# A change to a kernel

A Trainium2 kernel in Tile. Each change is traced through the code before it is run; then its result is given, and at the end why.

## The inputs

From the reference program:

~~~python
D_MODEL = 1024
BATCH = 1
SEQ = 1024
DEPTH = 1
D_MIX = D_MODEL
POOL_WINDOWS = (2, 4, 8, 16)
POOL_GROUPS = len(POOL_WINDOWS)
POOL_CH = 64
POOL_WIDTH = POOL_GROUPS * POOL_CH
MAX_WIN = max(POOL_WINDOWS)
HGRN_WIDTH = D_MIX - POOL_WIDTH
HGRN_HEAD_DIM = 128
HGRN_HEADS = HGRN_WIDTH // HGRN_HEAD_DIM
CHUNK = 64
D_FF = 4 * D_MODEL
RMS_EPS = 1e-5
IN_WIDTH = POOL_WIDTH + 4 * HGRN_WIDTH
kernel_name = "hymba_pool_hgrn2_hybrid"
_drawn_inputs = setup_inputs
def setup_inputs(seed: int = 0) -> dict:
    key = jax.random.key(seed)
    ks = jax.random.split(key, 12)
    f32 = jnp.float32
    x = jax.random.normal(ks[0], (BATCH, SEQ, D_MODEL), f32)
    norm_mix_g = 1.0 + 0.05 * jax.random.normal(ks[1], (DEPTH, D_MODEL), f32)
    w_in = jax.random.normal(ks[2], (DEPTH, D_MODEL, IN_WIDTH), f32) * D_MODEL ** -0.5
    pool_w = jax.random.normal(ks[3], (DEPTH, POOL_GROUPS, POOL_CH, POOL_CH), f32) * POOL_CH ** -0.5
    pool_scale = 1.0 + 0.1 * jax.random.normal(ks[4], (DEPTH, POOL_WIDTH), f32)
    hgrn_lb_logits = 0.5 * jax.random.normal(ks[5], (DEPTH, HGRN_WIDTH), f32)
    hgrn_norm_g = 1.0 + 0.05 * jax.random.normal(ks[6], (DEPTH, HGRN_WIDTH), f32)
    w_out = jax.random.normal(ks[7], (DEPTH, D_MIX, D_MODEL), f32) * D_MIX ** -0.5
    norm_mlp_g = 1.0 + 0.05 * jax.random.normal(ks[8], (DEPTH, D_MODEL), f32)
    w_up = jax.random.normal(ks[9], (DEPTH, D_MODEL, D_FF), f32) * D_MODEL ** -0.5
    w_down = jax.random.normal(ks[10], (DEPTH, D_FF, D_MODEL), f32) * D_FF ** -0.5
    final_norm_g = 1.0 + 0.05 * jax.random.normal(ks[11], (D_MODEL,), f32)
    return {"x": x, "norm_mix_g": norm_mix_g, "w_in": w_in, "pool_w": pool_w,
            "pool_scale": pool_scale, "hgrn_lb_logits": hgrn_lb_logits,
            "hgrn_norm_g": hgrn_norm_g, "w_out": w_out, "norm_mlp_g": norm_mlp_g,
            "w_up": w_up, "w_down": w_down, "final_norm_g": final_norm_g}
def setup_inputs(seed=0):
    import zlib
    import numpy as np
    out = dict(_drawn_inputs(seed))
    spreads = {}
    factors = {}
    for name, (base, spread) in spreads.items():
        noise = np.random.default_rng([zlib.crc32(name.encode()), seed]).standard_normal(out[name].shape)
        drawn = base * np.exp(spread * noise) if base else spread * noise
        out[name] = __import__('jax').numpy.asarray(drawn.astype(out[name].dtype))
    for name, factor in factors.items():
        out[name] = (out[name] * factor).astype(out[name].dtype)
    return out
~~~

## The kernel

This version passes the check below.

~~~python
from contextlib import ExitStack
import numpy as np
import concourse.bass as bass
import concourse.tile as tile
from concourse import mybir
from concourse.masks import make_identity
from concourse._compat import with_exitstack
F32 = mybir.dt.float32
F32R = mybir.dt.float32r
BF16 = mybir.dt.bfloat16
U8 = mybir.dt.uint8
AF = mybir.ActivationFunctionType
ALU = mybir.AluOpType
P = 128
S = 1024
D = 1024
NT = S // P
KT = D // P
POOL_W = 256
HW = 768
NH = 6
D_FF = 4096
EPS = 1e-5
WINDOWS = (2, 4, 8, 16)
PAD = 16
MIXED_AT = 3
LAGS = {"start": 9, "near": (3, 0), "level": 4, "64": 2, "keys": 3, "updates": 2, "output": 4}
WARM_UP = 14
MIX_ORDER = (2, 3, 4, 5, 6, 0, 1, 7)
LEVELS = (1, 2, 4, 8, 16, 32)
FF_GROUP = 4
N_GROUPS = D_FF // (P * FF_GROUP)
def storage_tile(chunk):
    return chunk // 2 + chunk % 2 * (NT // 2)
def storage_rows():
    order = np.empty((NT, P), np.int64)
    for c in range(NT):
        chunk = np.arange(c * P, (c + 1) * P)
        order[storage_tile(c)] = chunk[::-1] if c % 2 else chunk
    return order.reshape(S)
@with_exitstack
def kernel_body(
    ctx: ExitStack,
    tc: tile.TileContext,
    x: bass.AP,
    x_t: bass.AP,
    norm_mix_g: bass.AP,
    w_in: bass.AP,
    pool_w: bass.AP,
    pool_scale: bass.AP,
    hgrn_lb_logits: bass.AP,
    hgrn_norm_g: bass.AP,
    w_out: bass.AP,
    norm_mlp_g: bass.AP,
    w_up: bass.AP,
    w_down: bass.AP,
    final_norm_g: bass.AP,
    masks_in: bass.AP,
    pool_const: bass.AP,
    out: bass.AP,
):
    nc = tc.nc
    pe, act, dve, pool = nc.tensor, nc.scalar, nc.vector, nc.gpsimd
    const = ctx.enter_context(tc.tile_pool(name="const", bufs=1))
    big = ctx.enter_context(tc.tile_pool(name="big", bufs=4))
    psd = ctx.enter_context(tc.tile_pool(name="psd", bufs=3, space=bass.MemoryType.PSUM))
    pss = ctx.enter_context(tc.tile_pool(name="pss", bufs=2, space=bass.MemoryType.PSUM))
    psm = ctx.enter_context(tc.tile_pool(name="psm", bufs=3, space=bass.MemoryType.PSUM))
    def dense_ps(name):
        return psd.tile([P, 512], F32, tag="dense", name=name)
    def score_ps(name):
        return pss.tile([P, 512], F32, tag="score", name=name)
    def misc_ps(name):
        return psm.tile([P, 512], F32, tag="misc", name=name)
    ident = const.tile([P, P], F32, name="ident")
    make_identity(nc, ident)
    dmask = const.tile([P, 32], U8, name="dmask")
    lmask = const.tile([P, len(LEVELS) * 2, NT // 2, 32], U8, name="lmask")
    ones = const.tile([P, 32], F32, name="ones")
    pconst = const.tile([P, 2, PAD + 1], F32, name="pconst")
    nhalf = const.tile([P, NT], F32, name="nhalf")
    pool.memset(nhalf, -0.5)
    junk = const.tile([P, 512], BF16, name="junk")
    g1 = const.tile([P, KT], F32, name="g1")
    pscale = const.tile([P, 2], F32, name="pscale")
    hg = const.tile([P, NH], F32, name="hg")
    lbl = const.tile([P, NH], F32, name="lbl")
    lb = const.tile([P, NH], F32, name="lb")
    om = const.tile([P, NH], F32, name="om")
    pw = const.tile([P, 2, P], F32, name="pw")
    def bcast_row(row, name):
        t = const.tile([P, D], F32, tag="gb", name=name)
        nc.sync.dma_start(t, row.partition_broadcast(P))
        return t
    def split(hi, lo, src):
        act.copy(hi, src)
        dve.tensor_tensor(out=lo, in0=src, in1=hi.bitcast(F32), op=ALU.subtract)
    def mm3(ps, lhs, rhs, start, stop):
        (lh, ll), (rh, rl) = lhs, rhs
        pe.matmul(ps, lh, rh, start=start, stop=False)
        pe.matmul(ps, lh, rl, start=False, stop=False)
        pe.matmul(ps, ll, rh, start=False, stop=stop)
    def rstd_of(ss, n, width, small, name):
        ms = small.tile([P, n], F32, tag="ms", name=f"ms_{name}")
        dve.tensor_scalar(ms, ss, 1.0 / width, EPS, op0=ALU.mult, op1=ALU.add)
        r = small.tile([P, n], F32, tag="rstd", name=f"rstd_{name}")
        pool.tensor_tensor(out=r, in0=ms, in1=nhalf[:, :n], op=ALU.pow)
        return r
    def transposed(src, hi, lo, col, name):
        for b in range(2):
            pt = misc_ps(f"pt_{name}_{b}")
            for j in range(4):
                pe.transpose(pt[:, j * P:(j + 1) * P], src[:, (4 * b + j) * P:(4 * b + j + 1) * P], ident)
            pv = pt.rearrange("p (j t) -> p j t", j=4)
            split(hi[:, 4 * b:4 * b + 4, col:col + P], lo[:, 4 * b:4 * b + 4, col:col + P], pv)
    def big_pair(name):
        return [
            tuple(big.tile([P, KT, 512], F32R, tag="big", name=f"{name}_{part}{h}") for part in ("hi", "lo"))
            for h in range(2)
        ]
    small = ctx.enter_context(tc.tile_pool(name="small", bufs=4))
    wring = {"raw": [], "split": [], "n": 0}
    wring["raw"] += [ctx.enter_context(tc.tile_pool(name="wraw", bufs=2))] * 2
    wring["split"] += [ctx.enter_context(tc.tile_pool(name="wsplit", bufs=4))] * 4
    def load_w(src, shape, name, queue=nc.sync):
        n = wring["n"]
        wring["n"] += 1
        raw = wring["raw"][n % len(wring["raw"])].tile([P, *shape], F32, tag="raw", name=f"raw_{name}")
        queue.dma_start(raw, src)
        pool_ = wring["split"][n % len(wring["split"])]
        hi = pool_.tile([P, *shape], F32R, tag="whi", name=f"whi_{name}")
        lo = pool_.tile([P, *shape], F32R, tag="wlo", name=f"wlo_{name}")
        split(hi, lo, raw)
        return hi, lo
    w_in_v = w_in[0].rearrange("(j p) c -> p j c", p=P)
    w_up_v = w_up[0].rearrange("(j p) c -> p j c", p=P)
    mixp = tc.alloc_tile_pool(name="mixp", bufs=NH, side="right")
    mix = [None] * KT
    with ExitStack() as pa:
        ha = pa.enter_context(tc.tile_pool(name="ha", bufs=2))
        HALF = S // 2
        V0 = POOL_W + 2 * HW
        def strided(t, offset, dims):
            ap = t[:, :] if len(t.shape) == 2 else t.rearrange("p a b -> p (a b)")
            return bass.AP(ap.tensor, ap.offset + offset, [ap.ap[0], *[list(d) for d in dims]])
        def queries(t, m):
            return strided(t, m, [(HALF - m, 2), (2 * m, HALF // (2 * m)), (1, m)])
        def keys(t, m):
            return strided(t, 0, [(HALF + m, 2), (2 * m, HALF // (2 * m)), (1, m)])
        def sibling(t, of_keys, m):
            n = HALF // m
            off, step = (1, n - 1) if of_keys else (0, n + 1)
            return strided(t, off, [(step, 2), (2, n // 2), (0, m)])
        def v_weights(pair):
            c0 = V0 + pair * 256
            return [load_w(w_in_v[:, 4 * b:4 * b + 4, c0:c0 + 256], [4, 256], f"v{pair}_{b}") for b in range(2)]
        warm = small.tile([P, 1], F32, tag="ss", name="warm")
        act.activation(warm, nhalf[:, :1], AF.Square)
        act.dma_start(g1, norm_mix_g)
        dve.memset(junk, 0.0)
        for i in range(WARM_UP):
            pe.matmul(score_ps(f"warm_{i}"), junk[:, :P], junk, start=True, stop=True)
        x_t_v = x_t.rearrange("(j p) t -> p j t", p=P)
        def load_xt(h, b, tag, bufs=2):
            t = ha.tile([P, 2, HALF], F32, tag=tag, name=f"xt_{h}_{b}", bufs=bufs)
            nc.sync.dma_start(t, x_t_v[:, 2 * b:2 * b + 2, h * HALF:(h + 1) * HALF])
            return t
        def load_rows(i):
            t = ha.tile([P, D], F32, tag=("T", "Kn")[i % 2], name=f"xn_{i}", bufs=1)
            nc.sync.dma_start(t, x[0, i * P:(i + 1) * P, :])
            return t
        scores = ha.tile([P, NT, P], F32, name="scores", tag="scores", bufs=1)
        hT = big_pair("hT")
        vts = {}
        pool.memset(pw, 0.0)
        pool.memset(scores, 0.0)
        rms_col = const.tile([P, NT], F32, name="rms_col")
        rms_row = const.tile([P, S], F32, tag="gb", name="rms_row")
        def split_xt(t, h, b):
            for e in range(2):
                j = 2 * b + e
                hi, lo = hT[h][0][:, j, :], hT[h][1][:, j, :]
                act.activation(hi, t[:, e, :], AF.Copy, scale=g1[:, j:j + 1])
                dve.scalar_tensor_tensor(
                    out=lo, in0=t[:, e, :], scalar=g1[:, j:j + 1], in1=hi.bitcast(F32), op0=ALU.mult, op1=ALU.subtract
                )
        def row_scales(h, tiles):
            ss = small.tile([P, 4], F32, tag="sso", name=f"ssx_{h}")
            for i, t in enumerate(tiles):
                squares = ha.tile([P, D], BF16, tag="pair", name=f"squares_{h}_{i}", bufs=3)
                act.activation(squares, t, AF.Square, accum_out=ss[:, i:i + 1])
            ms = small.tile([P, 4], F32, tag="ms", name=f"msx_{h}")
            dve.tensor_scalar(ms, ss, 1.0 / D, EPS, op0=ALU.mult, op1=ALU.add)
            r = rms_col[:, 4 * h:4 * h + 4]
            pool.tensor_tensor(out=r, in0=ms, in1=nhalf[:, :4], op=ALU.pow)
            rb = ha.tile([P, 4, P], F32, tag="pair", name=f"rb_{h}", bufs=3)
            dve.tensor_copy(rb, r[:, :, None].to_broadcast([P, 4, P]))
            pt = misc_ps(f"pt_rms_{h}")
            for i in range(4):
                pe.transpose(pt[:, i * P:(i + 1) * P], rb[:, i, :], ident)
            act.copy(rms_row[:, h * HALF:(h + 1) * HALF], pt)
        def finish(work):
            while True:
                try:
                    next(work)
                except StopIteration as end:
                    return end.value
        def dense_V(pair, ws, i):
            if i == 0:
                for hd in (2 * pair, 2 * pair + 1):
                    vts[hd] = ha.tile([P, NT, P], F32, tag="V", name=f"V_{hd}", bufs=3)
            ps = dense_ps(f"ps_v{pair}_{i}")
            for e in range(2):
                h, c = hT[(i + e) // 4], ((i + e) % 4) * P
                for j in range(KT):
                    w = ws[j // 4]
                    mm3(
                        ps[:, e * 256:(e + 1) * 256],
                        (h[0][:, j, c:c + P], h[1][:, j, c:c + P]),
                        (w[0][:, j % 4, :], w[1][:, j % 4, :]),
                        j == 0, j == KT - 1,
                    )
                    if j % 2:
                        yield
            return ps
        def scaled_V(pair, ps, i):
            for hd in range(2):
                for e in range(2):
                    act.activation(
                        vts[2 * pair + hd][:, i + e, :], ps[:, e * 256 + hd * P:e * 256 + (hd + 1) * P],
                        AF.Copy, scale=rms_col[:, i + e:i + e + 1],
                    )
        def col_tile(c0, name):
            return load_w(w_in_v[:, :, c0:c0 + P], [KT, P], name)
        def dense_T(dst, w, h, name):
            ps = dense_ps(f"ps_{name}_{h}")
            for j in range(KT):
                mm3(ps, (w[0][:, j, :], w[1][:, j, :]), (hT[h][0][:, j, :], hT[h][1][:, j, :]), j == 0, j == KT - 1)
                yield
            rv, pv = rms_row[:, h * HALF:(h + 1) * HALF], ps
            if len(dst.shape) == 3:
                rv, pv = rv.rearrange("p (c t) -> p c t", t=P), pv.rearrange("p (c t) -> p c t", t=P)
            dve.tensor_tensor(out=dst, in0=pv, in1=rv, op=ALU.mult)
            return ps
        def gated(t, w, h, name):
            sl = t[:, h * HALF:(h + 1) * HALF]
            ps = yield from dense_T(sl, w, h, name)
            act.activation(ps, sl, AF.Sigmoid)
            dve.tensor_tensor(out=sl, in0=ps, in1=sl, op=ALU.mult)
        def forget(f, k, w, h, hd):
            f, k = (t[:, h * HALF:(h + 1) * HALF] for t in (f, k))
            yield from dense_T(k, w, h, f"f{hd}")
            act.activation(f, k, AF.Sigmoid)
            act.activation(k, k, AF.Sigmoid, scale=-1.0)
            dve.tensor_scalar(k, k, om[:, hd:hd + 1], None, op0=ALU.mult)
            pool.tensor_scalar(f, f, om[:, hd:hd + 1], lb[:, hd:hd + 1], op0=ALU.mult, op1=ALU.add)
        def head_tiles(hd):
            return [ha.tile([P, S], F32, tag=tag, name=f"{tag}_{hd}") for tag in "QFK"]
        def gate_input(hd):
            return ha.tile([P, S], F32, tag="G", name=f"g_{hd}", bufs=1)
        def q_weights(hd):
            return col_tile(POOL_W + hd * P, f"q_{hd}")
        def f_weights(hd):
            return col_tile(POOL_W + HW + hd * P, f"f{hd}")
        xts, xns, w0 = {}, [], []
        for b, tag in enumerate("QQKK"):
            xts[0, b] = load_xt(0, b, tag)
            split_xt(xts[0, b], 0, b)
            if b < 2:
                c0 = V0
                w0.append(load_w(w_in_v[:, 4 * b:4 * b + 4, c0:c0 + 256], [4, 256], f"v0_{b}"))
        xns = [load_rows(i) for i in range(4)]
        wq = q_weights(0)
        for b, tag in enumerate("FFGS"):
            xts[1, b] = load_xt(1, b, tag, 2 if tag == "F" else 1)
            if b == 1:
                wf = f_weights(0)
            split_xt(xts[1, b], 1, b)
        xns += [load_rows(i) for i in range(4, NT)]
        pool.memset(ones, 1.0)
        mraw = ha.tile([P, len(LEVELS) * 2 + 1, 32], mybir.dt.int32, tag="Kn", name="mraw", bufs=1)
        nc.sync.dma_start(mraw, masks_in)
        nc.sync.dma_start(pconst, pool_const)
        nc.sync.dma_start(pscale, pool_scale)
        nc.sync.dma_start(hg, hgrn_norm_g)
        nc.sync.dma_start(lbl, hgrn_lb_logits)
        for k in range(2):
            for e in range(2):
                nc.sync.dma_start(pw[e * 64:(e + 1) * 64, k, e * 64:(e + 1) * 64], pool_w[0, 2 * k + e])
        for li in range(0, 2 * len(LEVELS), 2):
            act.copy(lmask[:, li:li + 2], mraw[:, li:li + 2, None, :].to_broadcast([P, 2, NT // 2, 32]))
        act.copy(dmask, mraw[:, 2 * len(LEVELS), :])
        mx = small.tile([P, NH], F32, tag="lbt", name="lb_shift")
        dve.tensor_tensor(out=mx, in0=lbl, in1=lbl, op=ALU.subtract)
        ex = small.tile([P, NH], F32, tag="lbt", name="lb_exp")
        act.activation(ex, mx, AF.Exp)
        rc = small.tile([P, NH], F32, tag="lbt", name="lb_rcp")
        dve.reciprocal(rc, ex)
        sm = small.tile([P, NH], F32, tag="lbt", name="lb_soft")
        dve.tensor_tensor(out=sm, in0=ex, in1=rc, op=ALU.mult)
        dve.tensor_tensor(out=lb, in0=sm, in1=sm, op=ALU.subtract)
        dve.tensor_scalar(om, lb, -1.0, 1.0, op0=ALU.mult, op1=ALU.add)
        q, f, k = head_tiles(0)
        for h in range(2):
            vps = [finish(dense_V(0, w0, i)) for i in (4 * h, 4 * h + 2)]
            row_scales(h, xns[4 * h:4 * h + 4])
            for e, ps in enumerate(vps):
                scaled_V(0, ps, 4 * h + 2 * e)
            finish(gated(q, wq, h, "q_0"))
            finish(forget(f, k, wf, h, 0))
        def column_sums(ps, terms, cols):
            for g in range(4):
                pe.matmul(ps[g * 32:(g + 1) * 32, cols], ones, terms[:, :, g, :], start=True, stop=True)
        def hgrn(hd, q, f, k, vt):
            sc = scores
            d0 = ha.tile([P, S], F32, tag="pair", name=f"d0_{hd}", bufs=3)
            dve.tensor_tensor(out=d0, in0=q, in1=k, op=ALU.mult)
            dve.tensor_tensor(out=q, in0=q, in1=f, op=ALU.mult)
            d1 = ha.tile([P, HALF], F32, tag="pair", name=f"d1_{hd}", bufs=3)
            dve.tensor_tensor(
                out=d1.rearrange("p (a n m) -> p a n m", a=2, m=1), in0=queries(q, 1), in1=keys(k, 1), op=ALU.mult
            )
            dec = ha.tile([P, S], F32, tag="T", name=f"dec_{hd}", bufs=1)
            t_m, off = deepen(q, k, f, dec, 0, 1)
            ps = score_ps(f"sc_{hd}_near")
            yield LAGS["near"][0]
            column_sums(ps, d0.rearrange("p (c g x) -> p c g x", g=4, x=32), slice(0, 256))
            yield LAGS["near"][1]
            column_sums(ps, d1.rearrange("p (c g x) -> p c g x", g=4, x=16), slice(256, 384))
            for g in range(4):
                pr = slice(g * 32, (g + 1) * 32)
                dve.copy_predicated(
                    sc[pr, :, pr], dmask[pr, None, :].to_broadcast([32, NT, 32]),
                    ps[pr, :256].rearrange("p (c x) -> p c x", x=32),
                )
                dve.copy_predicated(
                    strided(sc[pr], 1 + g * 32, [(HALF - 1, 2), (P, NT // 2), (2, 16)]),
                    lmask[pr, 0:2, :, g % 2 * 16:g % 2 * 16 + 16],
                    ps[pr, 256:384].rearrange("p (a c x) -> p a c x", a=2, x=16),
                )
            for li, m in enumerate(LEVELS[1:], 1):
                if m > 2:
                    t_m, off = deepen(q, k, t_m, dec, off, m // 2)
                kq = ha.tile([P, 2, HALF], F32, tag="pair", name=f"kq_{hd}_{m}", bufs=3)
                ks, qs = kq[:, 0, :], kq[:, 1, :].rearrange("p (a j x) -> p a j x", a=2, x=P // 2)
                act.copy(strided(ks, 0, [(m, 2), (2 * m, HALF // (2 * m)), (1, m)]), keys(k, m))
                act.copy(qs.rearrange("p a j (n m) -> p a (j n) m", m=m), queries(q, m))
                yield LAGS["level"]
                ps = score_ps(f"sc_{hd}_{m}")
                for c in range(NT // 2):
                    for g in range(2):
                        pe.matmul(
                            strided(ps[g * 64:(g + 1) * 64], c * 32, [(128, 2), (1, 32)]),
                            ks[:, c * P + g * 64:c * P + (g + 1) * 64], qs[:, :, c, g * 32:(g + 1) * 32],
                            start=True, stop=True,
                        )
                for g in range(2):
                    pr = slice(g * 64, (g + 1) * 64)
                    for a in range(2):
                        dve.copy_predicated(
                            strided(sc[pr], g * 64 + (a * HALF or m), [(P, NT // 2), (2 * m, 32 // m), (1, m)]),
                            lmask[pr, 2 * li + a, :, :].rearrange("p j (n m) -> p j n m", m=m),
                            ps[pr, a * P:(a + 1) * P].rearrange("p (j n m) -> p j n m", j=NT // 2, m=m),
                        )
            t_m, off = deepen(q, k, t_m, dec, off, 32)
            yield LAGS["64"]
            ps = score_ps(f"sc_{hd}_64")
            for i in (0, 4, 1, 5, 2, 6, 3, 7):
                a = i // 4 * 64
                pe.matmul(
                    ps[a:a + 64, i * 64:(i + 1) * 64], k[:, i * P + a:i * P + a + 64],
                    q[:, i * P + 64 - a:i * P + P - a], start=True, stop=True,
                )
            act.copy(sc[:64, :4, 64:], ps[:64, :256].rearrange("p (c t) -> p c t", c=4))
            act.copy(sc[64:, 4:, :64], ps[64:, 256:].rearrange("p (c t) -> p c t", c=4))
            t_m, off = deepen(q, k, t_m, dec, off, 64)
            kn = ha.tile([P, NT, P], F32, tag="Kn", name=f"kn_{hd}", bufs=1)
            st = ha.tile([P, NT, P], F32, tag="S", name=f"st_{hd}", bufs=1)
            yield LAGS["keys"]
            for b in range(2):
                pt = misc_ps(f"ptk_{hd}_{b}")
                for c in range(4 - b):
                    t0 = (4 * b + c) * P
                    pe.transpose(pt[:, c * P:(c + 1) * P], k[:, t0:t0 + P], ident)
                act.copy(kn[:, 4 * b:4 * b + 4 - b, :], pt[:, :(4 - b) * P].rearrange("p (c t) -> p c t", c=4 - b))
            yield LAGS["updates"]
            pus = []
            for b in range(2):
                pu = misc_ps(f"pu_{hd}_{b}")
                for c in range(4 - b):
                    i = 4 * b + c
                    pe.matmul(pu[:, c * P:(c + 1) * P], kn[:, i, :], vt[:, i, :], start=True, stop=True)
                pus.append(pu)
            for c in range(NT - 1):
                i, nxt = storage_tile(c), storage_tile(c + 1)
                u = pus[i // 4][:, (i % 4) * P:(i % 4 + 1) * P]
                if c == 0:
                    dve.tensor_copy(st[:, nxt, :], u)
                else:
                    dve.scalar_tensor_tensor(
                        out=st[:, nxt, :], in0=st[:, i, :], scalar=t_m[:, i:i + 1], in1=u, op0=ALU.mult, op1=ALU.add,
                    )
            yield LAGS["output"]
            on = ha.tile([P, NT, P], F32, tag="Kn", name=f"on_{hd}", bufs=1)
            for b in range(2):
                po = misc_ps(f"po_{hd}_{b}")
                for c in range(4):
                    i = 4 * b + c
                    pe.matmul(po[:, c * P:(c + 1) * P], sc[:, i, :], vt[:, i, :], start=True, stop=i == 0)
                    if i:
                        pe.matmul(po[:, c * P:(c + 1) * P], q[:, i * P:(i + 1) * P], st[:, i, :], start=False, stop=True)
                ss = small.tile([P, 4], F32, tag="sso", name=f"sso_{hd}_{b}")
                for c in range(4):
                    act.activation(junk[:, :P], po[:, c * P:(c + 1) * P], AF.Square, accum_out=ss[:, c:c + 1])
                r = rstd_of(ss, 4, P, small, f"o_{hd}_{b}")
                dve.tensor_tensor(
                    out=on[:, 4 * b:4 * b + 4, :], in0=po.rearrange("p (c t) -> p c t", c=4),
                    in1=r[:, :, None].to_broadcast([P, 4, P]), op=ALU.mult,
                )
            return on
        def deepen(q, k, t_m, dec, off, m):
            n = S // (2 * m)
            dve.tensor_tensor(out=queries(q, m), in0=queries(q, m), in1=sibling(t_m, False, m), op=ALU.mult)
            dve.tensor_tensor(out=keys(k, m), in0=keys(k, m), in1=sibling(t_m, True, m), op=ALU.mult)
            tv = t_m.rearrange("p (n two) -> p n two", two=2)
            nxt = dec[:, off:off + n]
            dve.tensor_tensor(out=nxt, in0=tv[:, :, 0], in1=tv[:, :, 1], op=ALU.mult)
            return nxt, off + n
        def mixed(hd, on, gate):
            t = mixp.tile([P, S], F32, tag="mix", name=f"mix_{2 + hd}")
            for b in range(2):
                pt = misc_ps(f"pto_{hd}_{b}")
                for c in range(4):
                    pe.transpose(pt[:, c * P:(c + 1) * P], on[:, 4 * b + c, :], ident)
                sl = slice(b * 512, (b + 1) * 512)
                dve.scalar_tensor_tensor(
                    out=t[:, sl], in0=pt, scalar=hg[:, hd:hd + 1], in1=gate[:, sl], op0=ALU.mult, op1=ALU.mult
                )
            mix[2 + hd] = t
        def by_chunk(ap, h):
            v = ap.rearrange("p (c two t) -> p c two t", two=2, t=P)[:, :, h, :]
            return v[:, :, ::-1] if h else v
        def pool_input(kt):
            u = ha.tile([P, S], F32, tag="GQ"[kt], name=f"u_{kt}", bufs=1 + kt)
            w = col_tile(kt * P, f"pool{kt}")
            for h in range(2):
                yield from dense_T(by_chunk(u, h), w, h, f"pool{kt}")
            wins = [ha.tile([P, S], F32, tag=tag, name=f"win{tag}_{kt}") for tag in "KF"]
            prev = u
            for lev in range(2 * kt + 2):
                sh = 1 << lev
                w = wins[lev % 2]
                dve.tensor_copy(w[:, :sh], prev[:, :sh])
                dve.tensor_tensor(out=w[:, sh:], in0=prev[:, sh:], in1=prev[:, :S - sh], op=ALU.add)
                prev = w
            for e in range(2):
                pr = slice(e * 64, (e + 1) * 64)
                w = wins[e]
                dve.tensor_tensor(out=w[pr, :PAD], in0=w[pr, :PAD], in1=pconst[pr, kt, :PAD], op=ALU.mult)
                dve.scalar_tensor_tensor(
                    out=u[pr, :], in0=w[pr, :], scalar=pconst[pr, kt, PAD:], in1=u[pr, :],
                    op0=ALU.mult, op1=ALU.subtract,
                )
            return u
        def pool_output(kt, u):
            t = ha.tile([P, S], F32, tag="V", name=f"mix_{kt}", bufs=3)
            for b in range(2):
                ps = misc_ps(f"psp_{kt}_{b}")
                pe.matmul(ps, pw[:, kt, :], u[:, b * 512:(b + 1) * 512], start=True, stop=True)
                for h in range(2):
                    c0 = h * 512 + b * 256
                    dve.tensor_scalar(
                        t[:, c0:c0 + 256].rearrange("p (c t) -> p c t", t=P), by_chunk(ps, h),
                        pscale[:, kt:kt + 1], None, op0=ALU.mult,
                    )
            mix[kt] = t
        def beside(hd):
            if hd + 1 < NH:
                heads[hd + 1] = q, f, k = head_tiles(hd + 1)
                wq = q_weights(hd + 1)
                for h in range(2):
                    yield from gated(q, wq, h, f"q_{hd + 1}")
                wf = f_weights(hd + 1)
                for h in range(2):
                    yield from forget(f, k, wf, h, hd + 1)
                if hd % 2 == 1:
                    pair = (hd + 1) // 2
                    vw = v_weights(pair)
                    for i in range(0, NT, 2):
                        ps = yield from dense_V(pair, vw, i)
                        scaled_V(pair, ps, i)
            else:
                u0 = yield from pool_input(0)
                u1 = yield from pool_input(1)
            gates[hd] = g = gate_input(hd)
            wg = col_tile(POOL_W + 3 * HW + hd * P, f"g_{hd}")
            for h in range(2):
                yield from gated(g, wg, h, f"g_{hd}")
                if hd + 1 == NH:
                    pool_output(h, (u0, u1)[h])
        heads, gates = {0: (q, f, k)}, {}
        with tc.manual_schedule(engines={mybir.EngineType.PE}):
            chain = hgrn(0, *heads[0], vts[0])
            lag = next(chain) + LAGS["start"]
            for hd in range(NH):
                work = beside(hd)
                step = 0
                while lag is not None:
                    for _ in range(lag):
                        next(work, None)
                    if step == MIXED_AT and hd:
                        mixed(hd - 1, on, gates[hd - 1])
                    step += 1
                    try:
                        lag = next(chain)
                    except StopIteration as end:
                        on, lag = end.value, None
                if hd + 1 < NH:
                    chain = hgrn(hd + 1, *heads[hd + 1], vts[hd + 1])
                    lag = next(chain)
                finish(work)
            mixed(NH - 1, on, gates[NH - 1])
        def row_block(src, r0, n, c0, name):
            return load_w(src[r0 * P:(r0 + n) * P, c0:c0 + 512].rearrange("(j p) c -> p j c", p=P), [n, 512], name)
        def out_weights(dh):
            blocks = [None] * (KT // 2)
            for j in MIX_ORDER[:-1:2]:
                blocks[j // 2] = row_block(w_out[0], j // 2 * 2, 2, dh * 512, f"wo_{dh}_{j // 2}")
            return blocks
        ws = out_weights(0)
        mT = big_pair("mT")
        for h in range(2):
            for j in MIX_ORDER:
                split(mT[h][0][:, j, :], mT[h][1][:, j, :], mix[j][:, h * 512:(h + 1) * 512])
    mixp.release()
    with ExitStack() as pb:
        xb = pb.enter_context(tc.tile_pool(name="xb", bufs=8, reuse_waits="tile"))
        wring["raw"].append(pb.enter_context(tc.tile_pool(name="wraw_b", bufs=1, reuse_waits="tile")))
        wring["split"] += [pb.enter_context(tc.tile_pool(name="wsplit_b", bufs=2, reuse_waits="tile"))] * 2
        hb = pb.enter_context(tc.tile_pool(name="hb", bufs=1, side="right", reuse_waits="tile"))
        xs = []
        for i in range(NT):
            t = xb.tile([P, D], F32, tag="x", name=f"x_{i}")
            nc.sync.dma_start(t, x[0, i * P:(i + 1) * P, :])
            xs.append(t)
        g2 = bcast_row(norm_mlp_g, "g2")
        sss = [small.tile([P, 2], F32, tag="ss2", name=f"ss2_{i}", bufs=8) for i in range(NT)]
        def rstd_of_parts(parts, name):
            for n, ss in enumerate(parts):
                t = small.tile([P, 1], F32, tag="part", name=f"ms{n}_{name}", bufs=8)
                if n == 0:
                    dve.tensor_scalar(t, ss, 1.0 / D, EPS, op0=ALU.mult, op1=ALU.add)
                else:
                    dve.scalar_tensor_tensor(out=t, in0=ss, scalar=1.0 / D, in1=ms, op0=ALU.mult, op1=ALU.add)
                ms = t
            r = small.tile([P, 1], F32, tag="rstd", name=f"rstd_{name}")
            pool.tensor_tensor(out=r, in0=ms, in1=nhalf[:, :1], op=ALU.pow)
            return r
        hns = []
        def mlp_input(i):
            transposed(hns[i], *h2T[i // 4], (i % 4) * P, f"h2_{i}")
        h2T = None
        for dh in range(2):
            if dh:
                ws = out_weights(dh)
            cs = slice(dh * 512, (dh + 1) * 512)
            pso = {}
            for i in range(NT):
                ahead = [i] if i > 1 else [0, 1] if i == 0 else []
                for e in ahead:
                    pso[e] = dense_ps(f"ps_o_{dh}_{e}")
                for n, j in enumerate(MIX_ORDER):
                    w = ws[j // 2]
                    for e in ahead:
                        m, c = mT[e // 4], (e % 4) * P
                        mm3(pso[e], (m[0][:, j, c:c + P], m[1][:, j, c:c + P]), (w[0][:, j % 2, :], w[1][:, j % 2, :]), n == 0, n == KT - 1)
                ps = pso[i]
                dve.tensor_tensor(out=xs[i][:, cs], in0=ps, in1=xs[i][:, cs], op=ALU.add)
                act.activation(junk, xs[i][:, cs], AF.Square, accum_out=sss[i][:, dh:dh + 1])
                if dh:
                    r = rstd_of_parts([sss[i][:, e:e + 1] for e in range(2)], f"n2_{i}")
                    hn = hb.tile([P, D], F32, tag="hid", name=f"hn_{i}", bufs=8)
                    dve.scalar_tensor_tensor(out=hn, in0=xs[i], scalar=r, in1=g2, op0=ALU.mult, op1=ALU.mult)
                    hns.append(hn)
                    if i == 4:
                        h2T = big_pair("h2T")
                    for n in {4: (0, 1), 5: (2,), 6: (3,)}.get(i, ()):
                        mlp_input(n)
        gf = bcast_row(final_norm_g[None, :], "gf")
        for g in range(N_GROUPS):
            hid = [
                tuple(hb.tile([P, S], F32R, tag="hid", name=f"hid{part}_{g}_{a}", bufs=8) for part in "hl")
                for a in range(FF_GROUP)
            ]
            wus = [load_w(w_up_v[:, :, (g * FF_GROUP + a) * P:(g * FF_GROUP + a + 1) * P], [KT, P], f"wu_{g}_{a}") for a in range(FF_GROUP)]
            order = [(a, h) for h in range(2) for a in range(FF_GROUP)] if g == 0 else [(a, h) for a in range(FF_GROUP) for h in range(2)]
            for a, h in order:
                ps = dense_ps(f"ps_u_{g}_{a}_{h}")
                w = wus[a]
                for j in range(KT):
                    mm3(ps, (w[0][:, j, :], w[1][:, j, :]), (h2T[h][0][:, j, :], h2T[h][1][:, j, :]), j == 0, j == KT - 1)
                r = hb.tile([P, 512], F32, tag="relu", name=f"relu_{g}_{a}_{h}", bufs=2)
                act.activation(r, ps, AF.Relu)
                sl = slice(h * 512, (h + 1) * 512)
                sq = hb.tile([P, 512], F32, tag="sq", name=f"sq_{g}_{a}_{h}", bufs=2)
                dve.tensor_tensor(out=sq, in0=ps, in1=r, op=ALU.mult)
                split(hid[a][0][:, sl], hid[a][1][:, sl], sq)
                if g == h == 0:
                    for n in ((4,), (5, 6), (7,), ())[a]:
                        mlp_input(n)
            wds = [
                [row_block(w_down[0], g * FF_GROUP + 2 * b, 2, dh * 512, f"wd_{g}_{dh}_{b}") for b in range(2)]
                for dh in range(2)
            ]
            last = g == N_GROUPS - 1
            pieces = [(i, c0, 512) for c0 in (0, 512) for i in range(NT)]
            if last:
                pieces = [(i, c0, n) for i in range(NT) for c0, n in ([(0, 512), (512, 512)] if i + 1 < NT else [(0, 512), (512, 256), (768, 256)])]
            for i, c0, n in pieces:
                cs = slice(c0, c0 + n)
                ps = dense_ps(f"ps_d_{g}_{c0}_{i}")[:, :n]
                c = slice(i * P, (i + 1) * P)
                for a in range(FF_GROUP):
                    w = wds[c0 // 512][a // 2]
                    wc = slice(c0 % 512, c0 % 512 + n)
                    mm3(ps, (hid[a][0][:, c], hid[a][1][:, c]), (w[0][:, a % 2, wc], w[1][:, a % 2, wc]), a == 0, a == FF_GROUP - 1)
                dve.tensor_tensor(out=xs[i][:, cs], in0=ps, in1=xs[i][:, cs], op=ALU.add)
                if not last:
                    continue
                if c0 == 0:
                    sss[i] = []
                    y = [hb.tile([P, 512], F32, tag=tag, name=f"y{tag}_{i}", bufs=2) for tag in ("relu", "sq")]
                ss = small.tile([P, 1], F32, tag="ss3", name=f"ss3_{i}_{c0}")
                act.activation(junk[:, :n], xs[i][:, cs], AF.Square, accum_out=ss)
                sss[i].append(ss)
                dve.tensor_tensor(out=y[c0 // 512][:, wc], in0=xs[i][:, cs], in1=gf[:, cs], op=ALU.mult)
                if c0 + n == D:
                    r = rstd_of_parts(sss[i], f"n3_{i}")
                    dve.tensor_scalar(y[0], y[0], r, None, op0=ALU.mult)
                    act.mul(y[1], y[1], r)
                    for oh in range(2):
                        (nc.sync, act)[oh].dma_start(out[0, i * P:(i + 1) * P, oh * 512:(oh + 1) * 512], y[oh])
_INS = [
    "x", "x_t", "norm_mix_g", "w_in", "pool_w", "pool_scale", "hgrn_lb_logits", "hgrn_norm_g",
    "w_out", "norm_mlp_g", "w_up", "w_down", "final_norm_g",
]
_BY_COLUMN = ["norm_mix_g", "pool_scale", "hgrn_lb_logits", "hgrn_norm_g"]
_OUTS = [((1, S, D), "float32")]
def _constants():
    s, col = np.arange(P)[:, None], np.arange(32)[None, :]
    masks = np.zeros((P, 2 * len(LEVELS) + 1, 32), np.int32)
    for li, m in enumerate(LEVELS):
        for odd in range(2):
            masks[:, 2 * li + odd, :] = s // m == 2 * ((s // 64 * 32 + col) // m) + odd
    masks[:, -1, :] = s % 32 == col
    pc = np.zeros((P, 2, PAD + 1), np.float32)
    for kt in range(2):
        for e in range(2):
            win = WINDOWS[2 * kt + e]
            pc[e * 64:(e + 1) * 64, kt, :PAD] = win / np.minimum(np.arange(PAD) + 1, win)
            pc[e * 64:(e + 1) * 64, kt, PAD] = 1.0 / win
    return {"masks": masks, "pool_const": pc}
def kernel(**inputs):
    import concourse.bacc as _bacc
    import concourse.tile as _tile
    from concourse import mybir as _mybir
    from concourse.bass_utils import run_bass_kernel_spmd as _run
    nc = _bacc.Bacc("TRN2", target_bir_lowering=False, num_devices=1)
    arrays, args = {}, []
    order = storage_rows()
    given = {n: np.ascontiguousarray(inputs[n]) for n in _INS if n != "x_t"}
    given["x"] = np.ascontiguousarray(given["x"][:, order])
    given["x_t"] = np.ascontiguousarray(given["x"][0].T)
    for n in _BY_COLUMN:
        given[n] = np.ascontiguousarray(given[n].reshape(-1, P).T)
    given = {n: given[n] for n in _INS}
    for name, a in {**given, **_constants()}.items():
        arrays[f"in_{name}_dram"] = a
        args.append(nc.dram_tensor(f"in_{name}_dram", a.shape, _mybir.dt.from_np(a.dtype), kind="ExternalInput").ap())
    for i, (shape, dtype) in enumerate(_OUTS):
        dt = _mybir.dt.from_np(np.dtype(dtype))
        args.append(nc.dram_tensor(f"out_{i}_dram", shape, dt, kind="ExternalOutput").ap())
    with _tile.TileContext(nc) as tc:
        kernel_body(tc, *args)
    r = _run(nc, [arrays], core_ids=[0])
    return np.ascontiguousarray(r.results[0]["out_0_dram"][:, np.argsort(order)])
~~~

## The check

Each version is built for the chip and then run in the instruction-level simulator with its race detector on. The run must end, and the outputs must be finite and agree with the reference within bounds. A version can fail by a data race, a semaphore race, a deadlock, NaN or inf, wrong values, a read of memory that it has not written, or a refusal by the build. The simulator fills memory that was never written with NaN and refuses most reads of bytes that still belong to an earlier tile. Tile gives a tile its slot at its first write; tiles of one tag take their slots in the order in which the code first writes them, while other ready work may be reordered; a deadlock over slots is found when the kernel is built.

## Change 1, to the kernel above

~~~diff
--- before.py
+++ after.py
@@ -122,14 +122,17 @@
     wring = {"raw": [], "split": [], "n": 0}
     wring["raw"] += [ctx.enter_context(tc.tile_pool(name="wraw", bufs=2))] * 2
     wring["split"] += [ctx.enter_context(tc.tile_pool(name="wsplit", bufs=4))] * 4
-    def load_w(src, shape, name, queue=nc.sync):
+    def w_tiles(shape, name):
         n = wring["n"]
         wring["n"] += 1
         raw = wring["raw"][n % len(wring["raw"])].tile([P, *shape], F32, tag="raw", name=f"raw_{name}")
-        queue.dma_start(raw, src)
         pool_ = wring["split"][n % len(wring["split"])]
         hi = pool_.tile([P, *shape], F32R, tag="whi", name=f"whi_{name}")
         lo = pool_.tile([P, *shape], F32R, tag="wlo", name=f"wlo_{name}")
+        return raw, hi, lo
+    def load_w(src, shape, name):
+        raw, hi, lo = w_tiles(shape, name)
+        nc.sync.dma_start(raw, src)
         split(hi, lo, raw)
         return hi, lo
     w_in_v = w_in[0].rearrange("(j p) c -> p j c", p=P)
@@ -163,7 +166,9 @@
         x_t_v = x_t.rearrange("(j p) t -> p j t", p=P)
         def load_xt(h, b, tag, bufs=2):
             t = ha.tile([P, 2, HALF], F32, tag=tag, name=f"xt_{h}_{b}", bufs=bufs)
-            nc.sync.dma_start(t, x_t_v[:, 2 * b:2 * b + 2, h * HALF:(h + 1) * HALF])
+            for e in range(2 if h == b == 0 else 1):
+                js = slice(e, e + 1) if h == b == 0 else slice(0, 2)
+                nc.sync.dma_start(t[:, js], x_t_v[:, 2 * b + js.start:2 * b + js.stop, h * HALF:(h + 1) * HALF])
             return t
         def load_rows(i):
             t = ha.tile([P, D], F32, tag=("T", "Kn")[i % 2], name=f"xn_{i}", bufs=1)
@@ -264,11 +269,14 @@
             return col_tile(POOL_W + HW + hd * P, f"f{hd}")
         xts, xns, w0 = {}, [], []
         for b, tag in enumerate("QQKK"):
+            if b % 2 == 0:
+                raw, hi, lo = w_tiles([4, 256], f"v0_{b // 2}")
+                w0.append((hi, lo))
+            js = slice(b % 2 * 2, b % 2 * 2 + 2)
+            nc.sync.dma_start(raw[:, js], w_in_v[:, 2 * b:2 * b + 2, V0:V0 + 256])
+            split(hi[:, js], lo[:, js], raw[:, js])
             xts[0, b] = load_xt(0, b, tag)
             split_xt(xts[0, b], 0, b)
-            if b < 2:
-                c0 = V0
-                w0.append(load_w(w_in_v[:, 4 * b:4 * b + 4, c0:c0 + 256], [4, 256], f"v0_{b}"))
         xns = [load_rows(i) for i in range(4)]
         wq = q_weights(0)
         for b, tag in enumerate("FFGS"):
~~~

### Trace

1. The diff, hunk by hunk.
- Hunk 1 splits `load_w` into `w_tiles` (counter, raw/hi/lo tiles of tags "raw", "whi", "wlo") and `load_w` (DMA plus split); the `queue` parameter goes.
- Hunk 2: `load_xt` for h == b == 0 issues two DMAs, one per `e`, into `t[:, e:e+1]`; otherwise one.
- Hunk 3: the first loop allocates v0 tiles at b = 0 and b = 2, loads two j rows per trip, splits them per trip, and does this before `load_xt`.

2. Hunk 1, callers. Is `queue` passed anywhere? `v_weights`, `col_tile`, `row_block` and the `wus` line call `load_w(src, shape, name)` with three arguments. No caller passes a queue. The body uses `n` for both the raw and split picks, and both are now inside `w_tiles`. Later `wring["raw"].append(...)` changes the lists, not the closure. The order of tile() calls is raw, hi, lo as before; first writes are raw (DMA), hi (act.copy), lo (dve). This closes.

3. Hunk 2, indices. At h = b = 0: `range(2 if h == b == 0 else 1)` gives e = 0, 1. js = slice(0,1), then slice(1,2). The source is `x_t_v[:, 0:1, 0:512]`, then `[:, 1:2, 0:512]`; the destination `t[:, 0:1]` of a [P, 2, 512] tile has shape [128, 1, 512]. The shapes agree and the union covers the tile. For (0,1): h == b is false, so js = slice(0,2) and the source is 2:4. For (1,1): h == b is true, but b == 0 is false, so one whole DMA. For (1,0): h == b is false. For (0,3): js.start = 0, source 6:8. All the same coverage as before.

4. Does partial indexing `t[:, js]` with two of three dims work? The passing code uses `w[:, :sh]` on 2-D tiles, and `lmask[:, li:li + 2]` on a 4-D tile with two indices. Trailing dims default to full, so this form is accepted.

5. Hunk 3, the loop by hand.
- b = 0: `w_tiles([4, 256], "v0_0")`, n = 0; js = slice(0,2); the DMA fills raw[:, 0:2] from `w_in_v[:, 0:2, 1792:2048]`. V0 = 256 + 1536 = 1792. The split covers hi/lo[:, 0:2].
- b = 1: no new tile, js = slice(2,4), DMA raw[:, 2:4] from `w_in_v[:, 2:4]`. The split covers 2:4.
- b = 2: `v0_1`, n = 1, js = slice(0,2), source j 4:6.
- b = 3: js = slice(2,4), source j 6:8.
The old tiles held w_in_v 0:4 and 4:8. `dense_V` reads `ws[j // 4]` at `j % 4`: j = 5 reads tile 1 row 1, which was written from source 5. The values agree, and all four rows of each tile are written before `dense_V`.

6. Name shadowing: do `raw, hi, lo` in this scope collide? `split_xt` assigns its own local hi, lo; `transposed` takes them as parameters. At kernel scope no nested function uses a free `raw`, `hi` or `lo`: `w_tiles` and `load_w` bind theirs locally, and `big_pair` uses `part`. `js` in `load_xt` is local. `c0` was removed from the loop: is it read later? `v_weights`, `pool_output` and the MLP loops each bind c0 themselves, and `col_tile` takes it as a parameter. This closes.

7. Does w0 keep its form? It appends (hi, lo) at b = 0 and b = 2, giving two pairs in order. `dense_V(0, w0, i)` takes `w[0][:, j % 4, :]` and `w[1]`. Correct.

8. Slot order. Raw has bufs=2: v0_0 takes slot 0, v0_1 slot 1, wq (n = 2) waits for v0_0's release, after both of its splits. The splits at b = 0 and 1 depend only on DMAs and free whi/wlo slots (4 each): v0_0, v0_1, q_0, f0 make exactly four. The next is q_1 (n = 4), which waits for the release of v0_0, read by `dense_V(0, w0, ...)` for h = 0 and 1 earlier in program order. The same four counts existed before. No wait cycle appears.

9. Order on the sync queue. Weights now precede the x_t loads. Do any sync DMAs wait for something behind them? "Q" and "K" have bufs=2, so b = 0..3 take free slots. Raw slots 0 and 1 are free at the start. The next waiting DMA is `load_rows(2)`, tag "T" bufs=1, after xn_0, which is read by `row_scales(0, ...)`.

10. That wait deserves a run. `xns = [load_rows(i) for i in range(4)]`: T holds xn_0, xn_2; Kn holds xn_1, xn_3, all bufs=1. xn_2 waits for the Square of xn_0, in `row_scales`, traced after dense_V and after the wq and "FFGS" loads. If sync and ACT were strictly program-ordered, sync would stall on xn_2 while ACT needs q_0's split before the Square. But scheduling reorders ready work outside `manual_schedule`, and these different tags are not ordered against each other, so Square of xn_0 can run first: it needs only ss, `squares` ("pair", bufs=3) and xn_0. These lines are untouched. The hunk changes only work with no unmet waits ahead of them: splits of arrived DMAs.

11. New partial accesses: act.copy of raw[:, 2:4] to hi[:, 2:4] while PE reads hi? The matmuls come after all splits in trace order, and Tile makes the read-after-write waits. Two DMAs into disjoint parts of one tile with separate readers: the reader waits on the DMA(s) that overlap it. The Trainium skill warns that two DMAs in flight sharing a semaphore can satisfy a wait early. Tile generates those semaphores itself, and the passing code already writes `pw` with four partial DMAs, so the form occurs without manual waits. Nothing here is hand-synchronised.

12. Operands: `split` on [128, 2, 256] slices: act.copy F32 to F32R, then `hi.bitcast(F32)` on a sliced AP. Does bitcast work on a slice with three dims? `transposed` passes `hi[:, 4*b:4*b+4, col:col+P]` to the same `split`, so sliced bitcast is in use. Offsets: rows of 512 elements start at 2048 bytes, aligned. Matmul operands remain rounded F32R written by ACT/DVE. Memory: same tiles, same sizes, no growth. All DMAs are SP, same dtype and with a contiguous last run of 256 or 512 elements.

13. Weighing. No byte lacks a writer and no index is off. The riskiest new access is the second-half split of v0 tiles through `raw`, `hi`, `lo` carried over from the preceding trip; it is closed by `if b % 2 == 0` allocating only on even trips, and by js = slice(2, 4) on odd trips matching source rows 2b:2b+2. A residual risk is that the scheduler's new order upsets the single-buffered T/Kn chain, for which no line gives a cycle. The forecast is that the version passes.

Verdict before the run: it passes the check (chance of passing: 93 in 100).

### Result

The version passed the check.

## Why change 1 passed

A near version deadlocked:

~~~text
DeadlockException: Deadlock detected!
Tile whi_q_0_204 (needed by I-206, InstTensorCopy from kernel.py::96) is waiting for a slot of tag 'whi' of pool 'wsplit' (bufs=4); all of that tag's slots are held by whi_v0_0_147, whi_v0_1_160, whi_v0_2_172, whi_v0_3_184.
Tile raw_q_1_662 (needed by I-663, InstDMACopy from kernel.py::129) is waiting for a slot of tag 'raw' of pool 'wraw' (bufs=2); all of that tag's slots are held by raw_f0_216, raw_q_0_202.
Tile g2_3675 (needed by I-3676, InstDMACopy from kernel.py::93) is waiting for a slot of tag 'gb' of pool 'const' (bufs=1); all of that tag's slots are held by rms_row_144.
[cut]
~~~

From that version to this one:

~~~diff
--- before.py
+++ after.py
@@ -123,12 +123,15 @@
     wring["raw"] += [ctx.enter_context(tc.tile_pool(name="wraw", bufs=2))] * 2
     wring["split"] += [ctx.enter_context(tc.tile_pool(name="wsplit", bufs=4))] * 4
-    def load_w(src, shape, name, queue=nc.sync):
+    def w_tiles(shape, name):
         n = wring["n"]
         wring["n"] += 1
         raw = wring["raw"][n % len(wring["raw"])].tile([P, *shape], F32, tag="raw", name=f"raw_{name}")
-        queue.dma_start(raw, src)
         pool_ = wring["split"][n % len(wring["split"])]
         hi = pool_.tile([P, *shape], F32R, tag="whi", name=f"whi_{name}")
         lo = pool_.tile([P, *shape], F32R, tag="wlo", name=f"wlo_{name}")
+        return raw, hi, lo
+    def load_w(src, shape, name):
+        raw, hi, lo = w_tiles(shape, name)
+        nc.sync.dma_start(raw, src)
         split(hi, lo, raw)
         return hi, lo
@@ -216,10 +219,9 @@
                 h, c = hT[(i + e) // 4], ((i + e) % 4) * P
                 for j in range(KT):
-                    per = KT // len(ws)
-                    w = ws[j // per]
+                    w = ws[j // 4]
                     mm3(
                         ps[:, e * 256:(e + 1) * 256],
                         (h[0][:, j, c:c + P], h[1][:, j, c:c + P]),
-                        (w[0][:, j % per, :], w[1][:, j % per, :]),
+                        (w[0][:, j % 4, :], w[1][:, j % 4, :]),
                         j == 0, j == KT - 1,
                     )
@@ -268,5 +270,10 @@
         xts, xns, w0 = {}, [], []
         for b, tag in enumerate("QQKK"):
-            w0.append(load_w(w_in_v[:, 2 * b:2 * b + 2, V0:V0 + 256], [2, 256], f"v0_{b}"))
+            if b % 2 == 0:
+                raw, hi, lo = w_tiles([4, 256], f"v0_{b // 2}")
+                w0.append((hi, lo))
+            js = slice(b % 2 * 2, b % 2 * 2 + 2)
+            nc.sync.dma_start(raw[:, js], w_in_v[:, 2 * b:2 * b + 2, V0:V0 + 256])
+            split(hi[:, js], lo[:, js], raw[:, js])
             xts[0, b] = load_xt(0, b, tag)
             split_xt(xts[0, b], 0, b)
~~~

The easiest place to break is the count of "whi" and "wlo" slots (bufs=4) at the start. Here `if b % 2 == 0` calls `w_tiles([4, 256], ...)` twice, so v0_0, v0_1, q_0 and f0 are exactly four. The second loads go into `raw[:, js]`, `hi[:, js]` and `lo[:, js]` of tiles already held.

The near version called `load_w` with `[2, 256]` in all four trips. The message shows whi_v0_0 to whi_v0_3 holding every slot while whi_q_0 waits. Smaller tiles did not help, because a slot is counted per tile.

Those slots are released only after the last `dense_V(0, w0, i)`, at i = 6. The "dense" tag has bufs=3 and its tiles are first written in code order: two V tiles, q_0 and f0 of h = 0, then the V tiles of h = 1. The h = 1 V tiles therefore stand behind ps_q_0_0, which needs whi_q_0. That closes the likely cycle; the PSUM link is read from the code, as the printed part of the message does not name it.

With two v0 tiles, q_0 and f0 get free slots. The next, q_1, needs the release of v0_0, whose last reader is `dense_V(0, w0, 6)` in h = 1, ahead of q_1 in the code. The deciding rule, tag order and slot count, comes from the check's text and the message. The build finds the deadlock, so nothing reached a chip.

The trace in hindsight. Step 8 decided it: "v0_0, v0_1, q_0, f0 make exactly four", with q_1 next and v0_0's last readers ahead of it. That is the count the near version broke. The step did not follow the "dense" tag, whose code order turns a fifth early tile into a cycle. The result settles for the build the doubt of step 10 about the T/Kn chain, which rested on a general statement about reordering, and step 11's reliance on Tile's waits for partial DMAs in the simulator only. Behaviour on a chip was not run.

To carry over. When a load is divided so that work starts sooner, count the tiles of each tag held until their last reader, and check whether that reader's output tile stands, in its own tag's order, behind a tile that needs the next slot. Partial writes into an already held tile add no slot.
